# A change to a kernel

A Trainium2 kernel in raw Bass. Each change is traced through the code before it is run; then its result is given, and at the end why.

## The inputs

From the reference program:

~~~python
D_MODEL = 2048
BATCH = 1
SEQ = 512
DEPTH = 1
CHUNK = 64
D_MIX = D_MODEL
N_ATTN_HEADS = 16
HEAD_DIM = 64
D_ATTN = N_ATTN_HEADS * HEAD_DIM
D_RNN = D_MIX - D_ATTN
N_RNN_BLOCKS = 16
RNN_BLOCK = D_RNN // N_RNN_BLOCKS
RNN_CONV_W = 4
RG_C = 8.0
D_FF = 3 * D_MODEL
FFN_CONV_W = 3
Q_BLOCK = 128
EPS = 1e-6
D_IN = 3 * D_ATTN + N_ATTN_HEADS + 2 * D_RNN
SPLITS = (D_ATTN, 2 * D_ATTN, 3 * D_ATTN, 3 * D_ATTN + N_ATTN_HEADS, 3 * D_ATTN + N_ATTN_HEADS + D_RNN)
kernel_name = "fox_rglru_hymba_sandwich_block"
_drawn_inputs = setup_inputs
def setup_inputs(seed: int = 0) -> dict:
    key = jax.random.key(seed)
    ks = jax.random.split(key, 24)
    f32 = jnp.float32
    nrm = lambda k, shape, s: jax.random.normal(k, shape, f32) * s
    gain = lambda k, shape: 1.0 + 0.02 * jax.random.normal(k, shape, f32)
    L = DEPTH
    u = jax.random.uniform(ks[10], (L, D_RNN), f32, 0.9, 0.999)
    a0 = u ** (1.0 / RG_C)
    rg_lambda = jnp.log(a0) - jnp.log1p(-a0)
    return {
        "x": jax.random.normal(ks[0], (BATCH, SEQ, D_MODEL), f32),
        "norm_mix_pre": gain(ks[1], (L, D_MODEL)),
        "w_in": nrm(ks[2], (L, D_MODEL, D_IN), D_MODEL ** -0.5),
        "b_forget": 2.0 + 0.5 * jax.random.normal(ks[3], (L, N_ATTN_HEADS), f32),
        "conv_rnn_w": nrm(ks[4], (L, RNN_CONV_W, D_RNN), RNN_CONV_W ** -0.5),
        "conv_rnn_b": nrm(ks[5], (L, D_RNN), 0.01),
        "w_rg_a": nrm(ks[6], (L, N_RNN_BLOCKS, RNN_BLOCK, RNN_BLOCK), RNN_BLOCK ** -0.5),
        "b_rg_a": nrm(ks[7], (L, D_RNN), 0.01),
        "w_rg_x": nrm(ks[8], (L, N_RNN_BLOCKS, RNN_BLOCK, RNN_BLOCK), RNN_BLOCK ** -0.5),
        "b_rg_x": nrm(ks[9], (L, D_RNN), 0.01),
        "rg_lambda": rg_lambda,
        "norm_attn_out": gain(ks[11], (L, D_ATTN)),
        "norm_rnn_out": gain(ks[12], (L, D_RNN)),
        "w_out": nrm(ks[13], (L, D_MIX, D_MODEL), D_MIX ** -0.5),
        "norm_mix_post": gain(ks[14], (L, D_MODEL)),
        "norm_ffn_pre": gain(ks[15], (L, D_MODEL)),
        "w_gate": nrm(ks[16], (L, D_MODEL, D_FF), D_MODEL ** -0.5),
        "w_up": nrm(ks[17], (L, D_MODEL, D_FF), D_MODEL ** -0.5),
        "conv_ffn_w": nrm(ks[18], (L, FFN_CONV_W, D_FF), FFN_CONV_W ** -0.5),
        "conv_ffn_b": nrm(ks[19], (L, D_FF), 0.01),
        "w_down": nrm(ks[20], (L, D_FF, D_MODEL), D_FF ** -0.5),
        "norm_ffn_post": gain(ks[21], (L, D_MODEL)),
    }
def setup_inputs(seed=0):
    import zlib
    import numpy as np
    out = dict(_drawn_inputs(seed))
    spreads = {}
    factors = {'b_rg_a': 26.838,
     'b_rg_x': 8.0,
     'norm_attn_out': 16.333,
     'norm_rnn_out': 17.232,
     'norm_mix_post': 3.389,
     'norm_ffn_pre': 3.309,
     'conv_ffn_b': 22.862,
     'norm_ffn_post': 16.402}
    for name, (base, spread) in spreads.items():
        noise = np.random.default_rng([zlib.crc32(name.encode()), seed]).standard_normal(out[name].shape)
        drawn = base * np.exp(spread * noise) if base else spread * noise
        out[name] = __import__('jax').numpy.asarray(drawn.astype(out[name].dtype))
    for name, factor in factors.items():
        out[name] = (out[name] * factor).astype(out[name].dtype)
    return out
~~~

## The kernel

This version passes the check below. Parts that the changes do not touch are left out, as marked.

~~~python
from contextlib import ExitStack
import concourse.bass as bass
from concourse import mybir
F32 = mybir.dt.float32
F32R = mybir.dt.float32r
ALU = mybir.AluOpType
ACT = mybir.ActivationFunctionType
AXX = mybir.AxisListType.X
P = 128
S = 512
D = 2048
KT = D // P
DA = 1024
NP = DA // P
HD = 64
RG_C = 8.0
FF = 3 * D
FT = FF // P
QT = S // P
UK = 8
UW = UK * P
EPS = 1e-6
SCALE = HD ** -0.5
# ... lines 24 to 30 left out
NS = FT - PLAIN
U_FAST = U_FF + 4 * PLAIN
# ... lines 33 to 38 stand in the diff
_n = 0
for _name, _w in (("g_pre", KT), ("conv_w", 4 * NP), ("conv_b", NP), ("b_a", NP), ("b_x", NP), ("lam", NP),
                  ("g_y", KT), ("g_post", KT), ("g_ffn", KT), ("ffn_w", 3 * FT), ("ffn_b", FT),
                  ("g_ffn_post", KT), ("b_forget", 1)):
# ... lines 43 to 61 left out
def at_least(eng, sem, value):
    if isinstance(value, int) and value <= 0:
        return
    eng.wait_ge(sem, value)
class Chain:
    def __init__(self, eng, sem):
        self.eng, self.sem, self.base, self.n = eng, sem, 0, 0
    def __call__(self, instruction):
        self.n += 1
        instruction.then_inc(self.sem, 1)
        self.eng.wait_ge(self.sem, self.base + self.n)
# ... lines 73 to 78 left out
def block_kernel(nc, xT, par_d, weights, gate_w, out):
    negc_d = nc.dram_tensor("negc", [2 * NP, S], F32, kind="Internal").ap()
    h_d = nc.dram_tensor("h_spill", [FT, P, S], F32, kind="Internal").ap()
    with ExitStack() as ctx:
        def sb_in(stack, name, shape, dt=F32):
            return stack.enter_context(nc.sbuf_tensor(name, [P, *shape], dt))
        def sb(name, shape, dt=F32):
            return sb_in(ctx, name, shape, dt)
        def sem(name):
            return ctx.enter_context(nc.semaphore(name))
        par = sb("par", [NPAR])
        raw = sb("raw", [2, UW])
        w_hi = sb("w_hi", [2, UW], F32R)
        w_lo = sb("w_lo", [2, UW], F32R)
        ones = sb("ones", [P])
        eps = sb("eps", [1])
        rms = sb("rms", [S])
        sq = sb("sq", [2, S])
        std = sq[:, 1]
# ... lines 98 to 115 stand in the diff
        xr = sb_in(mix, "xr", [S + 4])
        xc = sb_in(mix, "xc", [S])
# ... lines 118 to 132 left out
        v_hi = sb_in(mix, "v_hi", [QT, P], F32R)
        v_lo = sb_in(mix, "v_lo", [QT, P], F32R)
# ... lines 135 to 151 left out
        start.close()
        outp = ExitStack()
# ... lines 154 to 160 left out
        outp.close()
        ffn = ExitStack()
        tsum = sb_in(ffn, "tsum", [4, 2, UK, HS], F32R)
# ... lines 164 to 174 left out
        p1 = sb_in(ffn, "p1", [HS])
        pu = sb_in(ffn, "pu", [HS])
        pv = sb_in(ffn, "pv", [HS])
# ... lines 178 to 185 stand in the diff
            negc_landed lam_negabs lam_exp lam_ready
            gw_landed gw_hi_done gw_split q_taken q_hi_done q_split k_taken k_hi_done k_split
            v_taken vt_done v_hi_done v_split x_taken xc_done xc_hi_done xc_split g_taken gel_done
            qk_done s_taken max_done exp_done probs_ready pt_done pt_hi_done pt_split pv_done ya_taken
            gates_done gates_taken gate_funcs yr_done ysq_done ynorm_ready y_scaled wo_taken o_done osq_done osum_ready
# ... lines 191 to 198 stand in the diff
         f_taken, f_negabs, f_exp, negc_ready, negc_stored, negc_spread, negc_copied,
         negc_landed, lam_negabs, lam_exp, lam_ready,
# ... lines 201 to 204 left out
         wo_taken, o_done, osq_done, osum_ready,
         res_landed, og_scaled, x1_done, x1_stored, x1sq_done, x1sum_ready,
# ... lines 207 to 218 stand in the diff
        def col(name, i=0):
            c = COLS[name] + i
            return par[:, c:c + 1] if isinstance(c, int) else par[:, bass.ds(c, 1)]
        def tile_of(t, i, part=slice(0, P)):
            return t[part, i] if isinstance(i, int) else t[part, bass.ds(i, 1), :].rearrange("p a s -> p (a s)")
        def two_tiles(t, ku):
            return t[:, bass.ds(ku * 2, 2), :].rearrange("p a s -> p (a s)")
        def one_col(t, i):
# ... lines 227 to 237 stand in the diff
            k = (q + 2) % 3
            return (w_hi2[:], w_lo2[:]) if k == 2 else (w_hi[:, k], w_lo[:, k])
# ... lines 240 to 243 left out
        def _(sp):
            sp.dma_start(par[:], par_d).then_inc(par_landed, 16)
            for c, (k0, k1) in enumerate(X_CHUNKS):
                if c in (0, 2):
                    sp.dma_start(raw[:, c // 2], weights[c // 2]).then_inc(raw_landed[c // 2], 16)
                sp.dma_start(x_sb[:, k0:k1], xT[:, k0:k1]).then_inc(x_landed[c], 16)
            def whole_units(t0, t1):
                with sp.Fori(t0, t1) as t:
                    for s in range(2):
                        sp.wait_ge(split_done, t * 2 + (s - 1))
                        sp.dma_start(raw[:, s], weights[bass.ds(t * 2 + s, 1)].rearrange("a p n -> p (a n)")).then_inc(
                            raw_landed[s], 16)
            whole_units(1, U_FF // 2)
            for m in range(OPEN):
                s, half, c = m % 2, m // 4, m % 4 * 2 * P
                four = weights[U_FF:U_FF + OPEN].rearrange("(i h) p n -> h p i n", h=2)[half][:, :, c:c + 2 * P]
                sp.wait_ge(split_done, U_FF + m - 1)
                sp.dma_start(raw[:, s].rearrange("p (i n) -> p i n", i=4), four).then_inc(raw_landed[s], 16)
            whole_units((U_FF + OPEN) // 2, U_FAST // 2)
            for i in range(NS):
                u, q = U_FF + 4 * (PLAIN + i), U_FAST + 7 * (i - 1)
                if i < 2:
                    sp.wait_ge(t_formed, 2 + 2 * i)
                else:
                    sp.wait_ge(split_done, q - 7 + 3)
                sp.dma_start(raw_s1[:, i % 2], weights[u + 2]).then_inc(s1_half[i % 2], 16)
                sp.wait_ge(split_done, q + 1 if i else U_FAST - 1)
                if i:
                    sp.wait_ge(s2_done, i)
                sp.dma_start(raw[:, 0], weights[u]).then_inc(a11_landed, 16)
                if i:
                    sp.wait_ge(split_done, q + 4)
                else:
                    sp.wait_ge(t_formed, 2)
                sp.dma_start(raw_s3[:], weights[u + 2]).then_inc(s3_half, 16)
                sp.wait_ge(split_done, q + 5 if i else U_FAST)
                sp.dma_start(raw[:, 1], weights[u + 1]).then_inc(a12_landed, 16)
                if i:
                    sp.wait_ge(split_done, q + 7)
                else:
                    sp.wait_ge(t_formed, 6)
                sp.dma_start(raw_a22[:], weights[u + 3]).then_inc(a22_landed, 16)
            sp.wait_ge(split_done, U_HID - 6)
            sp.dma_start(raw[:, 0], weights[U_DOWN]).then_inc(raw_landed[0], 16)
            sp.wait_ge(split_done, U_HID - 2)
            sp.dma_start(raw[:, 1], weights[U_DOWN + 1]).then_inc(raw_landed[1], 16)
            with sp.Fori(1, GROUPS * PER_GROUP // 2) as t:
                for s in range(2):
# ... lines 292 to 297 stand in the diff
            pool.memset(eps[:], EPS)
            pool.memset(ones[:], 1.0).then_inc(consts_set, 1)
            pool.memset(ident[:], 0.0).then_inc(zeros_set, 1)
            pool.memset(mask[:], 0.0).then_inc(zeros_set, 1)
            pool.memset(xr[:, 0:4], 0.0).then_inc(zeros_set, 1)
            pool.memset(acc[:], 0.0).then_inc(zeros_set, 1)
# ... lines 304 to 306 left out
            pool.affine_select(out=ident[:], in_=ident[:], compare_op=ALU.not_equal, fill=1.0, base=0,
# ... lines 308 to 313 left out
            for i in range(KT // 2):
                pool.wait_ge(sq_done, 2 * i + 2)
                at_least(pool, sq_added, i)
                pool.tensor_tensor(acc[:], acc[:], x_sb[:, 2 * i + 1], ALU.add).then_inc(sq_added, 1)
            pool.wait_ge(sum_done, 1)
            pool.memset(acc[:], 0.0).then_inc(sums_cleared, 1)
# ... lines 320 to 342 left out
            def add_to_s1(i):
                pool.wait_ge(s1_half[i % 2], i // 2 * 16 + 16)
                pool.dma_start(raw_s1[:, i % 2], weights[U_FF + 4 * (PLAIN + i) + 3], accum_op=ALU.add).then_inc(
                    s1_landed[i % 2], 16)
            def add_to_s3(i):
                pool.wait_ge(s3_half, 16 * i + 16)
                pool.dma_start(raw_s3[:], weights[U_FF + 4 * (PLAIN + i)], accum_op=ALU.add).then_inc(s3_landed, 16)
# ... lines 350 to 361 left out
            def load_h(n):
                for e in range(2):
                    pool.wait_ge(h_stored[e], 16 * n + 16)
                half = PER_GROUP // 2
                at_least(pool, h_hi_done, n - half + 1)
                pool.dma_start(h_t[:, 2 * n:2 * n + 2], h_d[2 * n:2 * n + 2].rearrange("a p s -> p a s")).then_inc(
                    h_landed[n % half], 16)
            pool.wait_ge(unit_used, U_HID - 3)
            for n in range(12):
                load_h(n)
            store_h(FT - 1)
            pool.wait_ge(unit_used, U_HID)
# ... lines 374 to 383 stand in the diff
                act.wait_ge(raw_landed[s], (u - s) * 8 + 16)
                at_least(act, unit_used, u - 1)
                act.activation(w_hi[:, s], raw[:, s], ACT.Copy).then_inc(hi_done, 1)
            def split_down(n, s):
                act.wait_ge(raw_landed[s], (n - s) * 8 + (U_FAST * 8 + 16))
                act.wait_ge(unit_used, n + (U_HID - 1))
                act.activation(w_hi[:, s], raw[:, s], ACT.Copy).then_inc(hi_done, 1)
            def split_h(n, s, ku, first=False):
                if first:
                    act.wait_ge(h_landed[ku % 12], ku // 12 * 16 + 16)
                if not isinstance(n, int) or n > 1:
                    act.wait_ge(unit_used, n + (U_HID - 1))
                act.activation(h_half(act_hi, s), halves(two_tiles(h_t, ku)), ACT.Copy).then_inc(h_hi_done, 1)
            def root(n, bank, dst, width=D):
                act.wait_ge(sum_done, n)
                act.activation(dst, bank[:], ACT.Sqrt, scale=1.0 / width, bias=eps[:, 0:1]).then_inc(std_done, 1)
            def column_roots(n, sums):
                act.wait_ge(sum_done, n)
                act.activation(cols[:, 0], sums[:, 0:QT], ACT.Sqrt, scale=1.0 / D, bias=eps[:, 0:1]).then_inc(
                    std_done, 1)
            def pt_his(n, e):
                for b, (c, w) in enumerate(T_BANKS):
                    act.wait_ge(pt_done, n * 3 + (b + 1))
                    act.activation(pt_hi[e][:, c:c + w], PT[b][:, 0:w], ACT.Copy).then_inc(pt_hi_done, 1)
            def exps(n):
                for i, (qt, _, _, c) in enumerate(S_SEGS):
                    act.wait_ge(max_done, n * 4 + (i + 1))
                    seg = sm[:, c:c + P * (qt + 1)]
                    act.activation(seg, seg, ACT.Exp, bias=stats[:, 0, i:i + 1],
                                   accum_out=stats[:, 1, i:i + 1]).then_inc(exp_done, 1)
            def gates(p):
                act.wait_ge(gates_done, p)
                act.activation(rg[:], SB[1][:], ACT.Sigmoid, bias=col("b_a", p - 1)).then_inc(gates_taken, 1)
# ... lines 417 to 554 left out
            def gain_x1(k):
                act.wait_ge(act_split, AFTER_Y + k + KT // 2 + 1)
                for n in (k, k + KT // 2):
                    ins = act.activation(x1[:, n], x1[:, n], ACT.Copy, scale=col("g_ffn", n))
# ... lines 559 to 563 left out
            def last_tap(j):
                at_least(act, h_done, j)
                act.wait_ge(gate_taken, j + 1)
                act.activation(cv[:], gb[:, 2:2 + S], ACT.Identity, scale=col("ffn_w", j + 2 * FT),
                               bias=col("ffn_b", j)).then_inc(tap_done, 1)
# ... lines 569 to 611 left out
            def product_hi(i, n):
# ... lines 613 to 627 left out
                act.wait_ge(unit_used, U_FAST + q - 2)
                if q == 0:
                    act.wait_ge(t_formed, 8)
                act.activation(w_slot(q)[0], RAW_OF[n](i), ACT.Copy).then_inc(hi_done, 1)
# ... lines 632 to 634 left out
            for i in range(NS):
# ... lines 636 to 640 left out
                act.wait_ge(unit_used, U_FAST + 7 * i + 1)
                if i:
                    act.wait_ge(c21_done, i)
                act.activation(p1[:], banks[2 + 3 * (i % 2)][:, 0:HS], ACT.Copy).then_inc(p1_copied, 1)
# ... lines 645 to 652 left out
            split_down(0, 0)
            split_h(1, 1, 1, True)
# ... lines 655 to 663 stand in the diff
                    if g == 0 and i == 0:
                        split_down(1, 1)
                        last_tap(FT - 1)
                        continue
                    both(n + 1 + i, (i + 1) % 2, 1 + i, g == 0)
# ... lines 669 to 675 stand in the diff
                        both(t * 2 + (n + 2), 0, t * 2 + 2)
                else:
                    for m in range(5, PER_GROUP - 1):
                        both(m, m % 2, m, True)
# ... lines 680 to 689 stand in the diff
            def split(u, s):
                dve.wait_ge(hi_done, u + 1)
                dve.tensor_tensor(w_lo[:, s], raw[:, s], word(w_hi[:, s]), ALU.subtract).then_inc(split_done, 1)
            def split_h(n, s, ku):
                dve.wait_ge(h_hi_done, n + 1)
                dve.tensor_tensor(h_half(act_lo, s), halves(two_tiles(h_t, ku)), word(h_half(act_hi, s)),
                                  ALU.subtract).then_inc(h_split, 1)
            def split_down(n, s):
                dve.wait_ge(hi_done, n + (U_HID + 1))
                dve.tensor_tensor(w_lo[:, s], raw[:, s], word(w_hi[:, s]), ALU.subtract).then_inc(split_done, 1)
            def lo_of_scaled(k, src, gain, n):
                dve.wait_ge(act_hi_done, n + 1)
                dve.scalar_tensor_tensor(out=tile_of(act_lo, k), in0=tile_of(src, k), scalar=col(gain, k),
                                         in1=word(tile_of(act_hi, k)), op0=ALU.mult,
                                         op1=ALU.subtract).then_inc(act_split, 1)
            def invert_root(n, dst, src, inverted):
                dve.wait_ge(std_done, n)
                dve.reciprocal(dst, src).then_inc(rms_set, 1)
                dve.wait_ge(rms_set, inverted)
            def invert_columns():
                dve.wait_ge(std_done, 4)
                chain(dve.reciprocal(cols[:, 1], cols[:, 0]))
                shape = [P, QT, P]
                dve.tensor_tensor(sq[:, 0].rearrange("p (a b) -> p a b", a=QT),
                                  ident[:].unsqueeze(1).broadcast_to(shape),
                                  cols[:, 1].unsqueeze(2).broadcast_to(shape), ALU.mult).then_inc(diag_done, 1)
# ... lines 716 to 761 left out
            def logits(n, e, p):
# ... lines 763 to 767 left out
                for i, (qt, b, bc, c) in enumerate(S_SEGS):
                    w = P * (qt + 1)
                    dve.wait_ge(qk_done, n * 3 + (b + 1))
                    ins = dve.scalar_tensor_tensor(out=sm[:, c:c + w], in0=SB[b][:, bc:bc + w], scalar=SCALE,
# ... lines 772 to 781 left out
            def probabilities(n):
                dve.wait_ge(exp_done, n * 4 + 4)
                chain(dve.reciprocal(stats[:, 2], stats[:, 1]))
                for i, (qt, _, _, c) in enumerate(S_SEGS):
                    seg = sm[:, c:c + P * (qt + 1)]
                    ins = dve.tensor_scalar(seg, seg, stats[:, 2, i:i + 1], None, ALU.mult)
# ... lines 788 to 819 left out
            def add_squares(p, last=False):
                for e, a in enumerate((acc, acc_b)):
                    dve.wait_ge(ysq_done, p * 2 - 1 + e)
                    ins = dve.tensor_tensor(a[:], a[:], sq[:, e], ALU.add)
                    ins.then_inc(ynorm_ready, 1) if last else chain(ins)
            def convolution(p):
# ... lines 826 to 830 left out
                for tap in (2, 1, 0):
                    ins = dve.scalar_tensor_tensor(out=xc[:], in0=xr[:, 1 + tap:1 + tap + S],
# ... lines 833 to 940 left out
            def out_tile(t, s, after_taken=None):
                first, second = ((SB[0], SB[1]), (PT[0], PT[1]))[s]
                last = isinstance(t, int) and t == KT - 1
# ... lines 944 to 955 left out
                ins = dve.tensor_tensor(acc[:], acc[:], sq[:, 0], ALU.add)
# ... lines 957 to 998 left out
            def up_tile(j, bank, used):
# ... lines 1000 to 1002 left out
                dve.tensor_tensor(h_out[:, j % 2], bank[:], cv[:], ALU.mult).then_inc(h_done, 1)
            def add_x1_squares(k0, k1):
                for k in range(k0, k1):
                    dve.wait_ge(x1sq_done, k + 1)
                    ins = dve.tensor_tensor(acc[:], og[:, 0] if k == 1 else acc[:], og[:, k], ALU.add)
                    chain(ins) if k < KT - 1 else ins.then_inc(x1sum_ready, 1)
# ... lines 1009 to 1014 left out
            def quadrant(r, n):
                return x1[:, r, HS * n:HS * n + HS]
            t_f32 = sq[:].rearrange("p a (b n) -> p (a b) n", n=HS)
            def t_form(k):
                dve.wait_ge(x1_gained, k + 1)
                at_least(dve, t_split, k)
# ... lines 1021 to 1030 left out
                dve.tensor_tensor(tsum[:, :, 1, k], t_f32, word(tsum[:, :, 0, k]), ALU.subtract).then_inc(t_split, 1)
            def open_used(j, part):
# ... lines 1033 to 1038 stand in the diff
            taps(0)
            split(U_FF + 13, 1)
            up_tile(0, SB[1], open_used(0, 1))
            gate_in(1, PT[0], open_used(1, 0))
# ... lines 1043 to 1045 left out
            up_tile(1, PT[1], open_used(1, 1))
# ... lines 1047 to 1051 left out
            gate_in(3, PT[2], open_used(3, 0))
# ... lines 1053 to 1108 left out
            for i in range(NS):
# ... lines 1110 to 1119 left out
                dve.tensor_tensor(pu[:], b, p1[:], ALU.add).then_inc(pu_done, 1)
# ... lines 1121 to 1124 left out
                else:
                    up_tile(PLAIN - 1, PT[1], U_FAST)
                product_lo(i, 5)
                dve.wait_ge(unit_used, used + 4)
                dve.tensor_tensor(pv[:], b, p1[:], ALU.add).then_inc(pw_done, 1)
                dve.wait_ge(pw_done, i + 1)
                dve.tensor_tensor(up[:, HS:], pv[:], c, ALU.add).then_inc(c22_done, 1)
                product_lo(i, 6)
                dve.wait_ge(unit_used, used + 5)
                dve.tensor_tensor(gb[:, 2:2 + HS], a, rms[:, 0:HS], ALU.mult).then_inc(c11_taken, 1)
# ... lines 1135 to 1139 left out
                dve.wait_ge(unit_used, used + 6)
                dve.wait_ge(pu_done, i + 1)
                dve.tensor_tensor(pu[:], c, pu[:], ALU.add).then_inc(c12_done, 1)
                dve.wait_ge(c12_done, i + 1)
                dve.wait_ge(c11_taken, i + 1)
                dve.tensor_tensor(gb[:, 2 + HS:], pu[:], rms[:, HS:], ALU.mult).then_inc(gate_taken, 1)
                if i + 1 < NS:
                    product_lo(i + 1, 1)
            chain(dve.memset(acc[:], 0.0))
            split_down(0, 0)
            split_h(1, 1, 1)
            minus_c21(NS - 1)
# ... lines 1152 to 1171 stand in the diff
                    if g == 0 and i == 0:
                        split_down(1, 1)
                        taps(FT - 1)
                        continue
                    both(n + 1 + i, (i + 1) % 2, 1 + i)
                    if g == 0 and i == 1:
# ... lines 1178 to 1204 stand in the diff
                (ah, al), (bh, bl) = a, b
                pe.matmul(dst, ah, bh, start=start, stop=False, skip_group_check=goes_on)
                pe.matmul(dst, ah, bl, start=False, stop=False, skip_group_check=goes_on)
                return pe.matmul(dst, al, bh, start=False, stop=stop, skip_group_check=goes_on)
            def w_tile(s, c):
                return w_hi[:, s, c * P:c * P + P], w_lo[:, s, c * P:c * P + P]
            def unit(u, s, half, bank, start, stop, each=None, middle=None):
                pe.wait_ge(split_done, u + 1)
                for i in range(UK):
# ... lines 1214 to 1218 left out
                    last = product(bank[:], w_tile(s, i), (act_hi[:, k], act_lo[:, k]),
                                   start and i == 0, stop and i == UK - 1)
                last.then_inc(unit_used, 1)
            def tile(u, bank, between=None, middle=None, middle2=None):
                unit(u, 0, 0, bank, True, False, middle=middle)
                if between:
                    between()
                unit(u + 1, 1, 1, bank, False, True, middle=middle2)
            def channel_sum(bank, *srcs):
                for i, src in enumerate(srcs):
                    last = pe.matmul(bank[:], ones[:], src, start=(i == 0), stop=(i == len(srcs) - 1))
                last.then_inc(sum_done, 1)
            def column_sum(bank, src):
                for j in range(QT):
                    last = pe.matmul(bank[:, j:j + 1], src[:, P * j:P * j + P], ones[:, 0:1], start=True, stop=True)
                last.then_inc(sum_done, 1)
            def spread(bank):
                pe.wait_ge(diag_done, 1)
                pe.matmul(bank[:], ones[:], sq[:, 0], start=True, stop=True).then_inc(spread_done, 1)
            def scores(n, e):
                h = slice(HD * e, HD * e + HD)
                for i, (qt, b, bc, _) in enumerate(S_SEGS):
                    q = slice(P * qt, P * qt + P)
                    keys = slice(0, P * (qt + 1))
                    last = product(SB[b][:, bc:bc + P * (qt + 1)], (q_hi[h, q], q_lo[h, q]),
# ... lines 1244 to 1246 left out
            def transposes(n, e):
                pe.wait_ge(probs_ready, n + 1)
                at_least(pe, pt_split, n * 3)
                for i, (j, b, bc, _) in enumerate(T_SEGS):
                    for qt in range(j, QT):
                        c = S_COL[qt] + P * j
                        last = pe.transpose(PT[b][:, bc + P * (qt - j):bc + P * (qt - j) + P], sm[:, c:c + P],
# ... lines 1254 to 1256 left out
            def values(n, e):
                pe.wait_ge(pt_split, n * 3 + 3)
                for j in range(QT):
                    w = P * (QT - j)
                    pt = slice(T_COL[j], T_COL[j] + w)
                    last = product(PJ[e][:, P * j:S], (v_hi[:, j], v_lo[:, j]), (pt_hi[e][:, pt], pt_lo[e][:, pt]),
                                   j == 0, j == QT - 1)
                last.then_inc(pv_done, 1)
            def v_transposes(p):
                pe.wait_ge(v_taken, p)
                pe.wait_ge(g_taken, p)
                for j in range(QT):
                    last = pe.transpose(PJ[1][:, P * j:P * j + P], v_t[:, P * j:P * j + P], ident[:])
# ... lines 1270 to 1274 left out
            def pair(p, prev):
# ... lines 1276 to 1299 left out
                def spread_negc():
                    pe.wait_ge(negc_ready, 1)
                    for e in range(2):
                        last = pe.matmul(PT[e][:], pick[0:2 * NP, e], tt[0:2 * NP], start=True, stop=True)
# ... lines 1304 to 1313 left out
                for g in range(2):
                    last = product(SB[1 + g][:], (gw_hi[:, g], gw_lo[:, g]), (xc_hi[:], xc_lo[:]), True, True)
# ... lines 1316 to 1341 left out
            channel_sum(SB[2], acc[:])
            channel_sum(PT[2], acc_b[:])
# ... lines 1344 to 1351 left out
            column_sum(SB[2], acc)
            spread(PT[2])
            pe.wait_ge(wo_taken, KT)
            for m in range(OPEN):
                pe.wait_ge(split_done, U_FF + m + 1)
                for kt in range(2):
                    k = 2 * m + kt
                    pe.wait_ge(act_split, AFTER_Y + k + 1)
                    for i, bank in enumerate((SB[0], SB[1], PT[0], PT[1])):
                        last = product(bank[:], w_tile(m % 2, 2 * i + kt), (act_hi[:, k], act_lo[:, k]),
                                       k == 0, k == KT - 1)
                last.then_inc(unit_used, 1)
# ... lines 1364 to 1371 stand in the diff
            pe.wait_ge(gate_taken, 3)
            tile(U_FF + 16, PJ[0])
# ... lines 1374 to 1376 left out
            tile(U_FF + 20, PT[0])
            pe.wait_ge(h_done, 2)
            tile(U_FF + 22, PT[1])
            def quadrant(r, n):
                return lambda k: (act_hi[:, r * UK + k, HS * n:HS * n + HS], act_lo[:, r * UK + k, HS * n:HS * n + HS])
            def t_sum(t):
                return lambda k: (tsum[:, t, 0, k], tsum[:, t, 1, k])
            def fast_product(i, n, region, moving, start):
# ... lines 1385 to 1387 left out
                for k in range(UK):
                    w = slice(P * k, P * k + P)
                    last = product(region, (hi[:, w], lo[:, w]), moving(k), start and k == 0, k == UK - 1, not start)
                last.then_inc(unit_used, 1)
            pe.wait_ge(t_split, UK)
            for i in range(NS):
                a, b, c = [bank[:, 0:HS] for bank in banks[2 + 3 * (i % 2):5 + 3 * (i % 2)]]
                if i > 1:
                    pe.wait_ge(c11_taken, i - 1)
# ... lines 1397 to 1399 left out
                if i > 1:
                    pe.wait_ge(c21_done, i - 1)
# ... lines 1402 to 1404 left out
                if i > 1:
                    pe.wait_ge(c12_done, i - 1)
# ... lines 1407 to 1411 left out
                pe.wait_ge(pu_done, i + 1)
                fast_product(i, 3, b, t_sum(2), False)
                pe.wait_ge(p1_copied, i + 1)
                fast_product(i, 4, a, quadrant(1, 0), False)
                pe.wait_ge(c22_done, i + 1)
                fast_product(i, 5, c, quadrant(1, 1), False)
                fast_product(i, 6, b, t_sum(3), False)
            def down_unit(n, s, out_banks, start=False, stop=False):
# ... lines 1420 to 1437 stand in the diff
                if g == 1:
# ... lines 1439 to 1444 stand in the diff
                    down_unit(t * 2 + n, 0, out_banks)
                    down_unit(t * 2 + (n + 1), 1, out_banks)
                down_unit(n + PER_GROUP - 2, 0, out_banks)
                if g < GROUPS - 1:
# ... lines 1449 to 1458 stand in the diff
    import numpy as np
# ... lines 1460 to 1465 left out
    for name, v in (("g_pre", norm_mix_pre), ("conv_w", conv_rnn_w), ("conv_b", conv_rnn_b), ("b_a", b_rg_a),
                    ("b_x", b_rg_x), ("lam", rg_lambda), ("g_y", norm_attn_out), ("g_post", norm_mix_post),
                    ("g_ffn", norm_ffn_pre), ("ffn_w", conv_ffn_w), ("ffn_b", conv_ffn_b),
                    ("g_ffn_post", norm_ffn_post)):
# ... lines 1470 to 1481 left out
    for i, c in enumerate((0, DA, x0, x0 + DA, 2 * DA)):
# ... lines 1483 to 1502 left out
~~~

## The check

Each version is built for the chip and then run in the instruction-level simulator with its race detector on. The run must end, and the outputs must be finite and agree with the reference within bounds. A version can fail by a data race, a semaphore race, a deadlock, NaN or inf, wrong values, a read of memory that it has not written, or a refusal by the build. The simulator fills memory that was never written with NaN and refuses most reads of bytes that still belong to an earlier tile.

## Change 1, to the kernel above

~~~diff
--- before.py
+++ after.py
@@ -33,6 +33,8 @@
 U_HID = U_FAST + 7 * NS
 HS = S // 2
 GROUPS = 4
+ADDED = 4
+LIFTS = (4, 5, 0, 6, 7, 1, 8, 9, 2, 10, 11, 3, 12, 13, 14, 15)
 PER_GROUP = FT // 2
 NU = U_DOWN + GROUPS * PER_GROUP
 COLS = {}
@@ -98,18 +100,21 @@
         acc = sb("acc", [S])
         ident = sb("ident", [P])
         cols = sb("cols", [2, QT])
+        eps_y = sb("eps_y", [QT])
+        y_sq = sb("y_sq", [QT, GROUPS])
+        y_r = sb("y_r", [3, QT])
         banks = [ctx.enter_context(nc.psum_tensor(f"bank{i}", [P, S], F32)) for i in range(8)]
         PJ, SB, PT = banks[0:2], banks[2:5], banks[5:8]
         DOWN_BANKS = (banks[0:4], banks[4:8])
-        SUM = banks[0]
+        LIFT = banks[0:4]
         region_a = ExitStack()
         act_hi = sb_in(region_a, "act_hi", [KT, S], F32R)
         act_lo = sb_in(region_a, "act_lo", [KT, S], F32R)
         region_a.close()
         sb("act_hi_first", [KT // 2, S])
-        yd_a = sb("yd_a", [KT // 2, S])
+        y_a = sb("y_a", [2, D])
         sb("act_lo_first", [KT // 2, S])
-        yd_b = sb("yd_b", [KT // 2, S])
+        y_b = sb("y_b", [2, D])
         mix = ExitStack()
         y_t = sb_in(mix, "y_t", [KT, S])
         v_t = sb_in(mix, "v_t", [S])
@@ -178,8 +183,11 @@
         ffn.close()
         hid = ExitStack()
         h_t = sb_in(hid, "h_t", [FT, S])
-        sq_last = sb_in(hid, "sq_last", [4, S])
+        y_out = sb_in(hid, "y_out", [2, S])
         hid.close()
+        fin = ExitStack()
+        x1_b = sb_in(fin, "x1_b", [KT - ADDED, S])
+        fin.close()
         names = """par_landed hi_done split_done unit_used consts_set zeros_set
             act_hi_done act_split rnn_split sq_done sq_added sq_added_b sums_cleared sum_done std_done rms_set
             f_taken f_negabs f_exp negc_ready negc_stored negc_spread negc_copied
@@ -191,8 +199,9 @@
             res_landed og_scaled x1_done x1_stored x1sq_done x1sum_ready
             gate_taken tap_done conv_done gelu_done up_taken h_done h_hi_done h_split x1_gained t_formed t_hi_done t_split
             a11_landed a12_landed a22_landed s3_half s3_landed s2_done s4_done
-            p1_copied pu_done pw_done c22_done c11_taken c12_done c12_taken c21_done wd_scaled last_done
-            wd_taken wdsq_done wdsum_ready diag_done spread_done yd_scaled
+            p1_copied pu_done pw_done c22_done c11_taken c12_done c12_taken c21_done last_done
+            wd_taken wdsq_done y_summed y_std_done y_r_done y_scaled_a y_scaled_d diag_done spread_done eps_y_done
+            x1_back_landed lifted added taken
             stored dve_chain""".split()
         (par_landed, hi_done, split_done, unit_used, consts_set, zeros_set,
          act_hi_done, act_split, rnn_split, sq_done, sq_added, sq_added_b, sums_cleared, sum_done, std_done, rms_set,
@@ -207,12 +216,14 @@
          gate_taken, tap_done, conv_done, gelu_done, up_taken, h_done, h_hi_done, h_split, x1_gained, t_formed,
          t_hi_done, t_split,
          a11_landed, a12_landed, a22_landed, s3_half, s3_landed, s2_done, s4_done,
-         p1_copied, pu_done, pw_done, c22_done, c11_taken, c12_done, c12_taken, c21_done, wd_scaled, last_done,
-         wd_taken, wdsq_done, wdsum_ready, diag_done, spread_done, yd_scaled,
+         p1_copied, pu_done, pw_done, c22_done, c11_taken, c12_done, c12_taken, c21_done, last_done,
+         wd_taken, wdsq_done, y_summed, y_std_done, y_r_done, y_scaled_a, y_scaled_d, diag_done, spread_done,
+         eps_y_done, x1_back_landed, lifted, added, taken,
          stored, dve_chain) = [sem(n) for n in names]
         x_landed = [sem(f"x_landed{c}") for c in range(len(X_CHUNKS))]
         raw_landed = [sem(f"raw_landed{s}") for s in range(2)]
         h_stored = [sem(f"h_stored{s}") for s in range(2)]
+        y_added = [sem(f"y_added{s}") for s in range(2)]
         h_landed = [sem(f"h_landed{s}") for s in range(PER_GROUP // 2)]
         s1_half = [sem(f"s1_half{s}") for s in range(2)]
         s1_landed = [sem(f"s1_landed{s}") for s in range(2)]
@@ -227,11 +238,14 @@
             return t[:, i:i + 1] if isinstance(i, int) else t[:, bass.ds(i, 1)]
         def flat(t):
             return t[:].rearrange("p a s -> p (a s)")
-        def yd_tile(k):
-            return yd_a[:, k] if k < KT // 2 else yd_b[:, k - KT // 2]
+        def y_tile(i):
+            return y_a[:, i] if i < 2 else y_b[:, i - 2]
         def h_half(t, s, kt=None):
             r = 4 * s if kt is None else 4 * s + 2 * kt
             return t[:, r:r + (4 if kt is None else 2), HS:S]
+        def h_tokens(t, s, kt, i):
+            c = HS + i % 2 * P
+            return t[:, 4 * s + 2 * kt + i // 2, c:c + P]
         def halves(t):
             return t.rearrange("p (a n) -> p a n", n=HS)
         def w_slot(q):
@@ -292,6 +306,10 @@
                     sp.wait_ge(split_done, t * 2 + (U_HID + s - 1))
                     sp.dma_start(raw[:, s], weights[bass.ds(t * 2 + (U_DOWN + s), 1)].rearrange(
                         "a p n -> p (a n)")).then_inc(raw_landed[s], 16)
+            for k in range(0, KT - ADDED, 2):
+                sp.wait_ge(taken, k + 2)
+                sp.dma_start(out[:, ADDED + k:ADDED + k + 2], x1_b[:, k:k + 2]).then_inc(stored, 16)
+            sp.wait_ge(stored, 16 * (KT - ADDED) // 2)
         @block.gpsimd
         def _(pool):
             pool.dma_start(gw[:], gate_w[0]).then_inc(gw_landed, 16)
@@ -374,10 +392,13 @@
             for n in range(12, PER_GROUP):
                 load_h(n)
             pool.wait_ge(x1_stored, 16 * KT)
-            for k in range(KT):
-                pool.wait_ge(yd_scaled, k + 1)
-                pool.dma_start(out[:, k], yd_tile(k), accum_op=ALU.add).then_inc(stored, 16)
-            pool.wait_ge(stored, 16 * KT)
+            pool.wait_ge(h_split, 3 * PER_GROUP + 6)
+            pool.dma_start(x1_b[:], out[:, ADDED:KT]).then_inc(x1_back_landed, 16)
+            for k in range(ADDED):
+                pool.wait_ge(added, k + 1)
+                pool.dma_start(out[:, k], y_out[:, k % 2], accum_op=ALU.add).then_inc(y_added[k % 2], 16)
+            for e in range(2):
+                pool.wait_ge(y_added[e], 16 * ADDED // 2)
         @block.scalar
         def _(act):
             def split(u, s):
@@ -655,9 +676,10 @@
             def both(n, s, ku, first=False):
                 split_down(n, s)
                 split_h(n, s, ku, first)
-            def down_square(g, i):
-                act.wait_ge(wd_taken, 4 * g + i + 1)
-                act.activation(sq[:, 0], sq[:, 1], ACT.Square).then_inc(wdsq_done, 1)
+            def down_square(g, i, bank_ready, n):
+                act.wait_ge(bank_ready, n)
+                act.activation(sq[:, 0], DOWN_BANKS[g % 2][i][:], ACT.Square, accum_out=y_sq[:, i, g:g + 1]).then_inc(
+                    wdsq_done, 1)
             for g in range(GROUPS):
                 n = g * PER_GROUP
                 for i in range(4):
@@ -669,7 +691,7 @@
                     if g == 0 and i == 1:
                         gelu_gate(FT - 1)
                     if g:
-                        down_square(g - 1, i)
+                        down_square(g - 1, i, unit_used, U_HID + g * PER_GROUP)
                 if g:
                     with act.Fori(2, PER_GROUP // 2 - 1) as t:
                         both(t * 2 + (n + 1), 1, t * 2 + 1)
@@ -680,10 +702,23 @@
                 both(n + PER_GROUP - 1, 1, PER_GROUP - 1, g == 0)
                 if g < GROUPS - 1:
                     both(n + PER_GROUP, 0, 0)
-            for i in range(4):
-                act.wait_ge(wd_scaled, i + 1)
-                act.activation(sq_last[:, i], yd_tile(KT - 4 + i), ACT.Square).then_inc(wdsq_done, 1)
-            root(6, SUM, std)
+            for i in range(QT):
+                down_square(GROUPS - 1, i, last_done, i + 1)
+                act.wait_ge(y_summed, i + 1)
+                act.activation(y_r[:, 1, i:i + 1], y_r[:, 0, i:i + 1], ACT.Sqrt, scale=1.0 / D,
+                               bias=eps_y[:, i:i + 1]).then_inc(y_std_done, 1)
+                act.wait_ge(y_r_done, i + 1)
+                act.activation(y_tile(i)[:, 3 * S:], DOWN_BANKS[1][i][:], ACT.Copy, scale=y_r[:, 2, i:i + 1]).then_inc(
+                    y_scaled_a, 1)
+                act.activation(y_tile(i)[:, 2 * S:3 * S], y_tile(i)[:, 2 * S:3 * S], ACT.Copy,
+                               scale=y_r[:, 2, i:i + 1]).then_inc(y_scaled_a, 1)
+            for n, k in enumerate(LIFTS):
+                if k < ADDED:
+                    act.wait_ge(lifted, n + 1)
+                    if k > 1:
+                        act.wait_ge(y_added[k % 2], 16 * (k // 2))
+                    act.activation(y_out[:, k % 2], LIFT[n % 4][:], ACT.Copy, scale=col("g_ffn_post", k)).then_inc(
+                        added, 1)
         @block.vector
         def _(dve):
             chain = Chain(dve, dve_chain)
@@ -1033,6 +1068,7 @@
                 return U_FF + (OPEN if j < 2 else 4 * j + 2 + 2 * part)
             split(U_FF + 11, 1)
             invert_root(5, rms[:], std, 4)
+            dve.tensor_scalar(eps_y[:], PT[2][:, 0:QT], EPS / D, EPS * EPS, ALU.mult, ALU.add).then_inc(eps_y_done, 1)
             chain(dve.memset(gb[:, 0:2], 0.0))
             split(U_FF + 12, 0)
             gate_in(0, SB[0], open_used(0, 0))
@@ -1152,20 +1188,10 @@
             def both(n, s, ku):
                 split_down(n, s)
                 split_h(n, s, ku)
-            def add_down_square(t):
-                dve.wait_ge(wdsq_done, t + 1)
-                src = sq_last[:, t - (KT - 4)] if t >= KT - 4 else sq[:, 0]
-                ins = dve.tensor_tensor(acc[:], acc[:], src, ALU.add)
-                ins.then_inc(wdsum_ready, 1) if t == KT - 2 else chain(ins)
             def down_tile(g, i):
-                t = 4 * g + i
-                if i:
-                    add_down_square(t - 1)
-                else:
+                if not i:
                     dve.wait_ge(unit_used, U_HID + (g + 1) * PER_GROUP)
-                dve.tensor_tensor(sq[:, 1], DOWN_BANKS[g % 2][i][:], rms[:], ALU.mult).then_inc(wd_taken, 1)
-                dve.wait_ge(wd_taken, t + 1)
-                dve.tensor_scalar(yd_tile(t), sq[:, 1], col("g_ffn_post", t), None, ALU.mult)
+                dve.tensor_copy(y_tile(i)[:, S * g:S * g + S], DOWN_BANKS[g % 2][i][:]).then_inc(wd_taken, 1)
             for g in range(GROUPS):
                 n = g * PER_GROUP
                 for i in range(4):
@@ -1178,27 +1204,28 @@
                         fast_h(FT - 1, NS - 1)
                     if g:
                         down_tile(g - 1, i)
-                if g:
-                    add_down_square(4 * g - 1)
                 with dve.Fori(2, PER_GROUP // 2 - 1) as t:
                     both(t * 2 + (n + 1), 1, t * 2 + 1)
                     both(t * 2 + (n + 2), 0, t * 2 + 2)
                 both(n + PER_GROUP - 1, 1, PER_GROUP - 1)
                 if g < GROUPS - 1:
                     both(n + PER_GROUP, 0, 0)
-            for i in range(4):
-                dve.wait_ge(last_done, i + 1)
-                dve.tensor_tensor(yd_tile(KT - 4 + i), DOWN_BANKS[1][i][:], rms[:], ALU.mult).then_inc(wd_scaled, 1)
-                if i:
-                    add_down_square(KT - 4 + i - 1)
-            invert_root(6, rms[:], std, 5)
-            dve.wait_ge(wd_scaled, 4)
-            for k in range(KT):
-                if k < KT - 4:
-                    dve.tensor_tensor(yd_tile(k), yd_tile(k), rms[:], ALU.mult).then_inc(yd_scaled, 1)
-                else:
-                    dve.scalar_tensor_tensor(out=yd_tile(k), in0=yd_tile(k), scalar=col("g_ffn_post", k), in1=rms[:],
-                                             op0=ALU.mult, op1=ALU.mult).then_inc(yd_scaled, 1)
+            dve.wait_ge(wd_taken, QT * (GROUPS - 1))
+            dve.wait_ge(eps_y_done, 1)
+            for i in range(QT):
+                dve.wait_ge(wdsq_done, QT * (GROUPS - 1) + i + 1)
+                dve.tensor_reduce(y_r[:, 0, i:i + 1], y_sq[:, i], AXX, ALU.add).then_inc(y_summed, 1)
+                dve.wait_ge(y_std_done, i + 1)
+                dve.reciprocal(y_r[:, 2, i:i + 1], y_r[:, 1, i:i + 1]).then_inc(y_r_done, 1)
+                dve.wait_ge(y_r_done, i + 1)
+                dve.tensor_scalar(y_tile(i)[:, 0:2 * S], y_tile(i)[:, 0:2 * S], y_r[:, 2, i:i + 1], None,
+                                  ALU.mult).then_inc(y_scaled_d, 1)
+            dve.wait_ge(x1_back_landed, 16)
+            for n, k in enumerate(LIFTS):
+                if k >= ADDED:
+                    dve.wait_ge(lifted, n + 1)
+                    dve.scalar_tensor_tensor(out=x1_b[:, k - ADDED], in0=LIFT[n % 4][:], scalar=col("g_ffn_post", k),
+                                             in1=x1_b[:, k - ADDED], op0=ALU.mult, op1=ALU.add).then_inc(taken, 1)
         @block.tensor
         def _(pe):
             def product(dst, a, b, start, stop, goes_on=False):
@@ -1364,8 +1391,10 @@
             def x1_sum():
                 pe.wait_ge(x1sum_ready, 1)
                 channel_sum(SB[2], acc[:])
+                column_sum(PT[2], acc)
             tile(U_FF + 8, PJ[0])
             tile(U_FF + 10, PJ[1], between=x1_sum)
+            pe.wait_ge(eps_y_done, 1)
             tile(U_FF + 12, PT[2])
             pe.wait_ge(std_done, 5)
             tile(U_FF + 14, SB[2])
@@ -1420,18 +1449,19 @@
                 pe.wait_ge(split_done, n + (U_HID + 1))
                 pe.wait_ge(h_split, n + 1)
                 for kt in range(2):
+                    w = slice(S * kt, S * kt + S)
                     for i, bank in enumerate(out_banks):
-                        last = product(halves(bank[:]), w_tile(s, 4 * kt + i),
-                                       (h_half(act_hi, s, kt), h_half(act_lo, s, kt)),
-                                       start and kt == 0, stop and kt == 1)
+                        last = product(bank[:], (h_tokens(act_hi, s, kt, i), h_tokens(act_lo, s, kt, i)),
+                                       (w_hi[:, s, w], w_lo[:, s, w]), start and kt == 0, stop and kt == 1)
                 last.then_inc(unit_used, 1)
             def last_unit(n, s, out_banks):
                 pe.wait_ge(split_done, n + (U_HID + 1))
                 pe.wait_ge(h_split, n + 1)
                 for i, bank in enumerate(out_banks):
                     for kt in range(2):
-                        last = product(halves(bank[:]), w_tile(s, 4 * kt + i),
-                                       (h_half(act_hi, s, kt), h_half(act_lo, s, kt)), False, kt == 1)
+                        w = slice(S * kt, S * kt + S)
+                        last = product(bank[:], (h_tokens(act_hi, s, kt, i), h_tokens(act_lo, s, kt, i)),
+                                       (w_hi[:, s, w], w_lo[:, s, w]), False, kt == 1)
                     last.then_inc(last_done, 1)
             for g in range(GROUPS):
                 n, out_banks = g * PER_GROUP, DOWN_BANKS[g % 2]
@@ -1439,6 +1469,7 @@
                     pe.wait_ge(c21_done, NS)
                     pe.wait_ge(gate_taken, FT)
                 at_least(pe, wd_taken, 4 * (g - 1))
+                at_least(pe, wdsq_done, 4 * (g - 1))
                 down_unit(n, 0, out_banks, start=True)
                 down_unit(n + 1, 1, out_banks)
                 with pe.Fori(1, PER_GROUP // 2 - 1) as t:
@@ -1449,10 +1480,17 @@
                     down_unit(n + PER_GROUP - 1, 1, out_banks, stop=True)
                 else:
                     last_unit(n + PER_GROUP - 1, 1, out_banks)
-            pe.wait_ge(wdsum_ready, 1)
-            pe.matmul(SUM[:], ones[:], acc[:], start=True, stop=False)
-            pe.wait_ge(wdsq_done, KT)
-            pe.matmul(SUM[:], ones[:], sq_last[:, 3], start=False, stop=True).then_inc(sum_done, 1)
+            for n, k in enumerate(LIFTS):
+                if n >= 4:
+                    before = LIFTS[:n - 3]
+                    at_least(pe, taken, sum(b >= ADDED for b in before))
+                    at_least(pe, added, sum(b < ADDED for b in before))
+                for i in range(QT):
+                    if n == 0:
+                        pe.wait_ge(y_scaled_d, i + 1)
+                        pe.wait_ge(y_scaled_a, 2 * i + 2)
+                    last = pe.transpose(LIFT[n % 4][:, P * i:P * i + P], y_tile(i)[:, P * k:P * k + P], ident[:])
+                last.then_inc(lifted, 1)
 def kernel(x, norm_mix_pre, w_in, b_forget, conv_rnn_w, conv_rnn_b, w_rg_a, b_rg_a, w_rg_x, b_rg_x, rg_lambda,
            norm_attn_out, norm_rnn_out, w_out, norm_mix_post, norm_ffn_pre, w_gate, w_up, conv_ffn_w, conv_ffn_b,
            w_down, norm_ffn_post):
~~~

### Trace

1. The diff in order.
- Constants `ADDED = 4` and `LIFTS` are added.
- SBUF gains `eps_y`, `y_sq` and `y_r` (128 bytes per partition). `yd_a/yd_b` become `y_a/y_b` (same bytes), `sq_last` becomes the smaller `y_out`, and `x1_b` goes at the base of `h_t`. `LIFT` is banks 0-3.
- Semaphores: `wd_scaled`, `wdsum_ready`, `yd_scaled` go. `y_*`, `eps_y_done`, `x1_back_landed`, `lifted`, `added`, `taken`, `y_added[2]` come.
- SP stores pairs of `x1_b`. Pool loads `x1_b` from `out` and accumulates four tiles of `y_out`.
- ACT squares straight out of `DOWN_BANKS`, takes roots, scales, and lifts four tiles.
- DVE computes `eps_y` from `PT[2]`, copies the down banks, reduces, scales, and adds twelve tiles.
- PE adds `column_sum(PT[2], acc)`, swaps the operands of the down product, and ends with 64 transposes.

2. Space and aliasing. `y_a` is 2*2048*4 = 16384 bytes, as was `yd_a` at 8*512*4. It covers `act_hi` rows 8-15, while `h_half` touches rows 0-7 only. The first `y_tile` write waits for `unit_used` U_HID + 24, past the last `quadrant(1, ..)` product. Closed.

3. Down operands. `h_tokens` takes row 4s + 2kt + i//2, columns 256 + (i%2)*128. Row r holds tokens 0-255 and row r+1 tokens 256-511, so i = 3 gives row r+1, columns 384-511, which is token tile 3. The moving operand is `w_hi[:, s, S*kt:S*kt+S]`, the four old 128-column tiles `4*kt + i` side by side. The output is [128 tokens, 512 channels], one 2 KiB bank. Group g lands in `y_tile(i)[:, 512g:512g+512]`. Values correct.

4. Epsilon. The old path multiplied y by 1/sqrt(m + EPS), m being the mean square of x1. The mean square of the scaled y plus EPS is proportional to ms(y) + EPS*(m + EPS). `EPS / D` times the sum plus `EPS * EPS` is that. `column_sum` puts token tile j's sums in column j, partition = token. The arithmetic holds.

5. Who orders the read of `PT[2]`? The writer is PE, inside `tile(U_FF + 10, PJ[1], between=x1_sum)`: `channel_sum(SB[2], acc[:])`, then `column_sum(PT[2], acc)`, each with one `sum_done` increment. The reader is DVE: `invert_root(5, rms[:], std, 4)` and then `dve.tensor_scalar(eps_y[:], PT[2][:, 0:QT], ...)`.
Counting `sum_done`: the removed `root(6, SUM, std)` waited for the final sum, the only increment after x1's, so x1's channel sum was number 5 in the old code. DVE waits only for `std_done` 5. The root that raises it lies in omitted, unchanged lines, but before this point the old program never raised `sum_done` above 5, so that root cannot wait for 6. The new column sum is increment 6.

6. Does another wait close it? `split(U_FF + 11, 1)` waits `hi_done` U_FF+12. The ACT split behind it waits `unit_used` U_FF+10, and even U_FF+11 would be raised by `unit(u, 0, ...)` before `between()` runs. `dve.wait_ge(rms_set, inverted)` is DVE's own count. `pe.wait_ge(eps_y_done, 1)` protects the later overwrite only. No printed wait makes DVE wait for `sum_done` 6. The four small matmuls will often finish while ACT takes the root, but nothing orders them before the DVE read. It is an unordered PSUM write and read.

7. Do ACT and DVE share a down bank? For g = 1, i = 0, ACT waits `unit_used` U_HID+24 and runs `act.activation(sq[:, 0], DOWN_BANKS[g % 2][i][:], ACT.Square, ...)` on bank 0. DVE waits for the same value and runs `dve.tensor_copy(y_tile(i)..., DOWN_BANKS[g % 2][i][:])` on bank 0. The old code had ACT read `sq[:, 1]` after `wd_taken`; that wait is gone. `both` before each gives only the ACT-to-DVE edge of the splits, and both engines reach bank i right after the same pair of splits. The Trainium skill's PSUM page says reads against reads in one bank and quadrant collide as well. This repeats for i = 1..3 and for g = 2 and 3. Whether the check marks read against read is not shown.

8. `sq[:, 0]` is rewritten by ACT on each square, and no other engine reads it now. For group 3 a `y_summed` wait stands between the writes. In groups 1-3 of the loop no wait does, only ACT's queue order; its results are discarded, so no value depends on it, but whether the check accepts these unwaited rewrites is open.

9. Final norm. `wdsq_done` reaches 12 in the loop, then 12+i+1. DVE reduces `y_sq[:, i]` after that, ACT roots after `y_summed`, DVE inverts after `y_std_done`. ACT's in-place scale of columns 1024-1535 follows `y_r_done`, which follows DVE's `wait_ge(wd_taken, 12)`. Bank 4+i is read by ACT alone. Closed.

10. Lifts. At n = 0, PE waits `y_scaled_d` i+1 and `y_scaled_a` 2i+2. At n = 4, `before` is [4], giving `taken` 1, for bank 0. At n = 6, `before` is [4, 5, 0], giving `taken` 2 and `added` 1, for bank 2. At n = 15 the first twelve entries give `taken` 8 and `added` 4. No cycle. Group 2's readers of banks 0-3 are ordered through the wait on `wd_taken` 12 and through `wdsq_done`.

11. `x1_b` is 12 rows, which are ku 0-5. Pool waits `h_split` 78 = 3*24+6, so those rows are fully read. The load also follows `x1_stored`. SP's pair at k waits `taken` k+2 and the last wait is 96, six stores. The `y_out` rewrite at k = 2 waits `y_added[0]` 16, and the end waits 32 on each. Closed.

12. Weighing. Space, values, waits at the tail and deadlock look sound. The first fault met is step 5: DVE reads `PT[2]` with no edge from `column_sum`, whatever the schedule. Later comes the ACT and DVE overlap on the down banks. Both are data races; the remaining doubt is whether the detector sees an unordered pair whose timing happens to fall right. The forecast is a data race.

Verdict before the run: it fails with a data race (chance of passing: 17 in 100).

### Result

The version failed with a data race.

~~~text
PsumBankConflict: PSUM bank conflict (core 0): DVE READ(bank7) and the earlier PE WRITE(bank7) both use PSUM bank 7, partitions 0-31, and nothing orders them: the earlier instruction is PE instruction #3640 and engine DVE is only synchronized with PE instructions through #3636.
Prior Instruction I-8212 :  PE Matmult out=[dt.float32@bank7_set+3:[[512, 128], [1, 1]]] in=[dt.float32@ones_set:[[128, 128], [1, 1]], dt.float32@acc_set+384:[[512, 128], [1, 128]]] start_tensor_calc=True stop_tensor_calc=True tile_size=(128, 128) tile_position=(0, 0)  update:S[sum_done]++1
Current Instruction I-4440 : DVE TensorScalarPtr wait:S[rms_set]>=4 out=[dt.float32@eps_y_set:[[4, 128], [1, 4]]] in=[dt.float32@bank7_set:[[512, 128], [1, 4]], 0.00000000048828125, 0.000000000001] op0=AluOpType.mult reverse0=False op1=AluOpType.add reverse1=False apply_transpose=False is_tensor_scalar_addr=False is_scalar_tensor_tensor=False is_tensor_tensor_scan=False negate_second_output=False  update:S[eps_y_done]++1
~~~

## Trying a fix

Steps 5 and 6 found it: PE #3640 is `column_sum`'s fourth matmul into bank 7, and #3636, four earlier, ends `channel_sum`. DVE's reader I-4440 needs `sum_done` 6. Step 7's ACT/DVE bank overlap and the lost spacing of `sq[:, 0]` rewrites are mended too.

~~~diff
--- before.py
+++ after.py
@@ -679,4 +679,5 @@
             def down_square(g, i, bank_ready, n):
                 act.wait_ge(bank_ready, n)
+                at_least(act, wdsq_done, QT * g + i)
                 act.activation(sq[:, 0], DOWN_BANKS[g % 2][i][:], ACT.Square, accum_out=y_sq[:, i, g:g + 1]).then_inc(
                     wdsq_done, 1)
@@ -692,5 +693,5 @@
                         gelu_gate(FT - 1)
                     if g:
-                        down_square(g - 1, i, unit_used, U_HID + g * PER_GROUP)
+                        down_square(g - 1, i, wd_taken, QT * (g - 1) + i + 1)
                 if g:
                     with act.Fori(2, PER_GROUP // 2 - 1) as t:
@@ -1069,4 +1070,5 @@
             split(U_FF + 11, 1)
             invert_root(5, rms[:], std, 4)
+            dve.wait_ge(sum_done, 6)
             dve.tensor_scalar(eps_y[:], PT[2][:, 0:QT], EPS / D, EPS * EPS, ALU.mult, ALU.add).then_inc(eps_y_done, 1)
             chain(dve.memset(gb[:, 0:2], 0.0))
~~~

`sum_done` 6 follows the last column matmul, and PE reaches it without needing `eps_y_done`, so the wait orders the read and cannot close a cycle. ACT now squares a down bank only after DVE's copy, at the count the old code used, and after its own previous square. The remaining risk is a second fault hidden in the new tail, whose traced waits and counts look sound. Chance of passing: 82 in 100.

The patched version passed the check.

The run confirms the patched version as a whole, in the check and not on a chip. `sum_done` 6 cures the reported fault. No run tested the `wd_taken` or `wdsq_done` hunk alone. ACT's square gives up its overlap with DVE's copy; waiting for its own previous square may be more order than needed. "only after DVE's copy" is false for the last group, whose banks DVE does not copy: ACT waits `last_done`.

## Why change 1 failed

The Trainium skill's PSUM page asks that an access be ordered behind another engine's access to the same bank and quadrant. Before the change, x1's channel sum was the last sum ahead of this point, so the root's wait covered it.

A chip is exposed too: DVE could read sums not yet written, giving a wrong `eps_y`, or meet PE in the bank, which that page describes as a hardware error with wrong reads. How often the timing would hit is not run.

The trace in hindsight. Steps 5 and 6 decided it, and the message and the patched version bear out their count. Step 5 rested on omitted lines for the root that raises `std_done`, but bounded them by counting `sum_done`. Step 7 named a second fault, ACT and DVE reading the same down bank. The message does not report it, and the patched version orders the two reads, so whether this checker flags two reads stays open.

To carry over. When a second result with its own increment is appended after one that a consumer chain already waits for, count the semaphore and check that the new result's reader is ordered after the later increment, by its own wait or through another one, and not only after the earlier increment.
